# A change to a kernel

A Trainium2 kernel in Tile for eight cores. Each change is traced through the code before it is run; then its result is given, and at the end why.

## The inputs

From the reference program:

~~~python
D_MODEL = 1024
BATCH = 1
SEQ = 1024
DEPTH = 2
HEAD_DIM = 64
ROPE_THETA = 10000.0
EPS = 1e-6
N_MIXERS = 2
DIL_GROUPS = ((128, 1), (512, 4), (2048, 16))
N_DIL_GROUPS = len(DIL_GROUPS)
DIL_HEADS = D_MODEL // HEAD_DIM
DIL_WIDTH = DIL_HEADS * HEAD_DIM
DIL_IN = 3 * N_DIL_GROUPS * DIL_WIDTH + DIL_WIDTH
DIFF_HEADS = D_MODEL // HEAD_DIM // 2
DIFF_QK_DIM = HEAD_DIM
DIFF_V_DIM = 2 * HEAD_DIM
DIFF_WIDTH = DIFF_HEADS * DIFF_V_DIM
DIFF_QK_WIDTH = 2 * DIFF_HEADS * DIFF_QK_DIM
DIFF_IN = 2 * DIFF_QK_WIDTH + 2 * DIFF_WIDTH
Q_BLOCK = 128
N_DIL_LAYERS = (DEPTH + 1) // 2
N_DIFF_LAYERS = DEPTH // 2
kernel_name = "hybrid_dilated_diff_attention_trunk"
_drawn_inputs = setup_float32
def setup_float32(seed: int = 0) -> dict:
    key = jax.random.key(0)
    ks = jax.random.split(key, 12)
    f32 = jnp.float32
    x = jax.random.normal(ks[0], (BATCH, SEQ, D_MODEL), f32)
    norm_pre = 1.0 + 0.05 * jax.random.normal(ks[1], (DEPTH, D_MODEL), f32)
    norm_post = 1.0 + 0.05 * jax.random.normal(ks[2], (DEPTH, D_MODEL), f32)
    dil_w_in = jax.random.normal(ks[3], (N_DIL_LAYERS, D_MODEL, DIL_IN), f32) * D_MODEL ** -0.5
    dil_w_out = jax.random.normal(ks[4], (N_DIL_LAYERS, DIL_WIDTH, D_MODEL), f32) * DIL_WIDTH ** -0.5
    diff_w_in = jax.random.normal(ks[5], (N_DIFF_LAYERS, D_MODEL, DIFF_IN), f32) * D_MODEL ** -0.5
    diff_w_out = jax.random.normal(ks[6], (N_DIFF_LAYERS, DIFF_WIDTH, D_MODEL), f32) * DIFF_WIDTH ** -0.5
    diff_lambda_q1 = 0.1 * jax.random.normal(ks[7], (N_DIFF_LAYERS, DIFF_QK_DIM), f32)
    diff_lambda_k1 = 0.1 * jax.random.normal(ks[8], (N_DIFF_LAYERS, DIFF_QK_DIM), f32)
    diff_lambda_q2 = 0.1 * jax.random.normal(ks[9], (N_DIFF_LAYERS, DIFF_QK_DIM), f32)
    diff_lambda_k2 = 0.1 * jax.random.normal(ks[10], (N_DIFF_LAYERS, DIFF_QK_DIM), f32)
    diff_subln = 1.0 + 0.05 * jax.random.normal(ks[11], (N_DIFF_LAYERS, DIFF_V_DIM), f32)
    return {"x": x, "norm_pre": norm_pre, "norm_post": norm_post,
            "dil_w_in": dil_w_in, "dil_w_out": dil_w_out,
            "diff_w_in": diff_w_in, "diff_w_out": diff_w_out,
            "diff_lambda_q1": diff_lambda_q1, "diff_lambda_k1": diff_lambda_k1,
            "diff_lambda_q2": diff_lambda_q2, "diff_lambda_k2": diff_lambda_k2,
            "diff_subln": diff_subln}
def setup_float32(seed=0):
    import zlib
    import numpy as np
    out = dict(_drawn_inputs(seed))
    spreads = {}
    factors = {'diff_lambda_q2': 23.962,
     'diff_lambda_k2': 46.168,
     'diff_lambda_q1': 8.0,
     'diff_lambda_k1': 8.0}
    for name, (base, spread) in spreads.items():
        noise = np.random.default_rng([zlib.crc32(name.encode()), seed]).standard_normal(out[name].shape)
        drawn = base * np.exp(spread * noise) if base else spread * noise
        out[name] = __import__('jax').numpy.asarray(drawn.astype(out[name].dtype))
    for name, factor in factors.items():
        out[name] = (out[name] * factor).astype(out[name].dtype)
    return out
def setup_inputs():
    return {k: jnp.asarray(v).astype(jnp.bfloat16) for k, v in setup_float32(0).items()}
~~~

## The kernel

This version passes the check below. Lines that stand in the diff are not repeated here, as marked.

~~~python
# ... lines 1 to 3 stand in the diff
import concourse.bass as bass
from concourse import mybir
BF = mybir.dt.bfloat16
F32 = mybir.dt.float32
AF = mybir.ActivationFunctionType
ALU = mybir.AluOpType
EPS = 1e-6
GROUPS = [list(range(8))]
LAMBDA_INIT = 0.8 - 0.6 * math.exp(-0.3)
SCALE = 0.125
SQ_MAX = 1.845e19
MS_MAX = 3.4028235e38 / 256.0
def input_shard_spec():
    return {}
def _tables():
    f = 10000.0 ** (-np.arange(0, 64, 2, dtype=np.float32) / 64.0)
    pos = np.arange(1024, dtype=np.float32)
    ang = (f[:, None] * pos[None, :]).astype(np.float32)
    p = np.arange(128)
    cos = np.cos(ang)[p % 32]
    sin = np.sin(ang)[p % 32] * np.where((p % 64) < 32, -1.0, 1.0)[:, None]
    rope = np.stack([cos, sin], 1)
    own = np.zeros((8, 128, 2, 128), np.float32)
    for c in range(8):
        tok = np.concatenate([256 * q + 32 * c + np.arange(32) for q in range(4)])
        own[c] = rope[:, :, tok]
    k = p[:, None]
    q = p[None, :]
    m = np.zeros((128, 4, 128), np.float32)
    m[:, 0] = k <= q
    m[:, 1] = k >= q
    m[:, 2] = (k % 4 == q % 4) & (k // 4 <= q // 4)
    m[:, 3] = k % 4 == q % 4
    ident = np.eye(128, dtype=np.float32)
    swap = np.zeros((128, 128), np.float32)
    swap[p, p ^ 32] = 1.0
    fold = ((k % 32) == (q % 32)).astype(np.float32)
    sel = np.zeros((4, 128), np.float32)
    sel[p // 32, p] = 1.0
    return rope, own, m, ident, swap, fold, sel
# ... lines 44 to 49 stand in the diff
        nc.vector.tensor_scalar_add(v[:], src_ap, eps)
        r = sm.tile([128, n], F32, tag="rs_r" + tag, name="rs_r")
        nc.gpsimd.tensor_tensor(r[:], v[:], self.mhalf[:, 0:n], op=ALU.pow)
        return r
    def pt_tile(self, shape, name):
        return self.big.tile(shape, BF, tag="pT", bufs=16, name=name)
    def pj(self):
        return self.ps.tile([128, 512], F32, tag="pj", bufs=6, name="pj")
    def pjb(self, shape):
        return self.ps.tile(shape, BF, tag="pj", bufs=6, name="pjb")
    def prologue(self):
        nc, tc, ins = self.nc, self.tc, self.ins
        rope, own, m, ident, swap, fold, sel = _tables()
        b16 = ml_dtypes.bfloat16
        con, big = self.con, self.big
        t = lambda a, n: nc.inline_tensor(np.ascontiguousarray(a), name=n)
        d_rope = t(rope.reshape(128, 2048).astype(b16), "c_rope")
        d_own = t(own.reshape(1024, 256).astype(b16), "c_own")
        d_mask = t(m.reshape(128, 512).astype(b16), "c_mask")
        d_idsw = t(np.concatenate([ident, swap], 1).astype(b16), "c_idsw")
        d_fold = t(fold.astype(np.float32), "c_fold")
# ... lines 71 to 82 stand in the diff
        wv = ins["dil_w_in"][0].rearrange("(k p) c -> p k c", p=128)
        colbase = {"gate": 9216}
        for g in range(3):
            colbase["q%d" % g] = 1024 * g
            colbase["k%d" % g] = 3072 + 1024 * g
            colbase["v%d" % g] = 6144 + 1024 * g
# ... lines 89 to 117 stand in the diff
        xo = ins["x"][0].rearrange("(q c t) (j e) -> c j t q e", q=4, c=8, t=32, j=4)
        for j in range(4):
            nc.sync.dma_start(self.xr[32 * j:32 * j + 32], xo[bass.ds(pid, 1), j, :, :, :].rearrange("o t q e -> (o t) q e"))
        brow = con.tile([4, 3, 256], BF, name="brow")
        for i, v in enumerate((ins["norm_post"][0], ins["norm_pre"][1], ins["norm_post"][1])):
            nc.sync.dma_start(brow[:, i, :], v.rearrange("(j e) -> j e", j=4))
        sel_t = con.tile([4, 128], BF, name="sel")
        nc.sync.dma_start(sel_t[:], d_sel[:])
        self.fold = con.tile([128, 128], F32, name="fold")
        nc.sync.dma_start(self.fold[:], d_fold[:])
        lrow = con.tile([1, 4, 64], BF, name="lrow")
        for i, n in enumerate(("diff_lambda_q1", "diff_lambda_k1", "diff_lambda_q2", "diff_lambda_k2")):
            nc.sync.dma_start(lrow[:, i, :], ins[n][0:1, :])
        self.wo0 = big.tile([128, 8, 1024], BF, tag="S4", name="wo0")
# ... lines 132 to 145 stand in the diff
        self.w1 = {}
        w1v = ins["diff_w_in"][0].rearrange("(k p) c -> p k c", p=128)
        for n, base in (("k", 1024), ("q", 0), ("v", 2048), ("gate", 3072)):
            w = self.w1[n] = big.tile([128, 8, 1024], BF, tag={"k": "S5", "q": "S1", "v": "S6", "gate": "S2"}[n], name="w1" + n)
            for i in range(4):
                nc.sync.dma_start(w[:, 2 * i:2 * i + 2, :], w1v[:, 2 * i:2 * i + 2, base:base + 1024])
        self.wo1 = big.tile([128, 8, 1024], BF, tag="S3", name="wo1")
        wov1 = ins["diff_w_out"][0].rearrange("(k p) c -> p k c", p=128)
        for i in range(4):
            nc.sync.dma_start(self.wo1[:, 2 * i:2 * i + 2, :], wov1[:, 2 * i:2 * i + 2, :])
    def late_consts(self):
        nc, con = self.nc, self.con
        self.gb = con.tile([128, 3, 256], BF, name="gb")
        for i, w in ((0, 2), (2, 1)):
# ... lines 160 to 169 stand in the diff
        lj = con.tile([128, 64], F32, name="lj")
        for i in range(2):
            nc.vector.scalar_tensor_tensor(lj[:], lv[:, 2 * i, :], 1.0, lv[:, 2 * i + 1, :], op0=ALU.mult, op1=ALU.mult, accum_out=ls[:, i:i + 1])
        le = con.tile([128, 2], F32, name="le")
        nc.scalar.activation(le[:], ls[:], AF.Exp)
        self.nlam = con.tile([128, 1], F32, name="nlam")
# ... lines 176 to 231 stand in the diff
        nc.scalar.activation(th[:], p, AF.Tanh, scale=0.5)
# ... lines 233 to 239 stand in the diff
        lo = 128 * bs[0]
        sc = [self.pj(), self.pj()]
        def key(b):
            if not prev:
                return h, b
            if g == 0:
                return (h, b - 1) if b else (h - 1, 3)
            return h - 1, b
        for b in bs:
            kh, kb = key(b)
            for hh in range(2):
                r = slice(64 * hh, 64 * hh + 64)
                nc.tensor.matmul(sc[hh][:, 128 * b:128 * b + 128], self.cols(g, self.k0[kh][g][r, :], kb), self.cols(g, self.q0[h][g][r, :], b), start=True, stop=True)
        pT = self.pt_tile([128, 2, 512], "pT")
        for hh in range(2):
            nc.scalar.activation(pT[:, hh, lo:], sc[hh][:, lo:], AF.Exp, scale=SCALE)
        mi = (2 if g == 2 else 0) + (1 if prev else 0)
        for hh in range(2):
            v = pT[:, hh, lo:].rearrange("p (b e) -> p b e", e=128)
# ... lines 259 to 274 stand in the diff
        den = self.work.tile([128, 512], F32, tag="den", bufs=1, name="den")
        rc = self.small.tile([128, 16], F32, tag="rc", bufs=2, name="rc")
        rec = self.work.tile([128, 512], F32, tag="rec", bufs=1, name="rec")
# ... lines 278 to 306 stand in the diff
            for j in range(4):
                nc.tensor.matmul(po[32 * j:32 * j + 32, :], lhs(r), wo[:, r, 256 * j:256 * j + 256], start=(r == 0), stop=(r == 7), tile_position=(0, 32 * j))
    def mid(self, h):
        nc = self.nc
# ... lines 311 to 358 stand in the diff
        nc = self.nc
        pt = self.pjb([128, 4, 128])
# ... lines 361 to 366 stand in the diff
        kh, kb = kt // 4, kt % 4
        sc = [self.pj(), self.pj()]
        qv = self.qT[h][:].rearrange("d q r t -> d (q r t)")
        lo = 128 * b0
        for s in range(2):
            r = slice(64 * s, 64 * s + 64)
            nc.tensor.matmul(sc[s][:, lo:], self.tile1(self.kT[kh][r], kb), qv[r, lo:], start=True, stop=True)
        pT = self.pt_tile([128, 2, 512], "p1T")
        lo = 128 * b0
        for s in range(2):
            nc.scalar.activation(pT[:, s, lo:], sc[s][:, lo:], AF.Exp, scale=SCALE)
# ... lines 378 to 384 stand in the diff
        n = 4 * h + b + 1
# ... lines 386 to 391 stand in the diff
        rl = sm.tile([128, 1], F32, tag="rl", bufs=3, name="rl")
        nc.vector.tensor_tensor(rl[:], r[:, 1:2], self.nlam[:], op=ALU.mult)
        t = wk.tile([128, 128], F32, tag="ot", bufs=3, name="ot")
        nc.vector.tensor_scalar_mul(t[:], o[:, 0, 0:128], r[:, 0:1])
        od = wk.tile([128, 128], F32, tag="od", bufs=3, name="od")
        nc.vector.scalar_tensor_tensor(od[:], o[:, 1, 0:128], rl[:], t[:], op0=ALU.mult, op1=ALU.add)
        nc.vector.tensor_scalar(od[:], od[:], SQ_MAX, -SQ_MAX, op0=ALU.min, op1=ALU.max)
        ms = sm.tile([128, 1], F32, tag="oms", bufs=3, name="oms")
        junk = wk.tile([128, 128], BF, tag="junk", bufs=2, name="junko")
        nc.scalar.activation(junk[:], od[:], AF.Square, scale=1.0 / 16.0, accum_out=ms[:])
        r0 = self.rstd(ms[:], 1, "o", 0.5 * EPS)
        rs = sm.tile([128, 1], F32, tag="rso", bufs=3, name="rso")
        nc.vector.scalar_tensor_tensor(rs[:], ms[:], MS_MAX, r0[:], op0=ALU.is_lt, op1=ALU.mult)
# ... lines 405 to 425 stand in the diff
        yg = self.work.tile([128, 8, 32], BF, tag="yg", bufs=2, name="yg")
# ... lines 427 to 448 stand in the diff
                tc.sbuf_pool(name="work", bufs=2) as work, tc.sbuf_pool(name="small", bufs=4) as small, \
                tc.psum_pool(name="ps", bufs=1) as ps:
            self.con, self.big, self.work, self.small, self.ps = con, big, work, small, ps
            self.prologue()
            H = range(2)
            uTa = big.tile([128, 2, 8, 512], BF, tag="S2", name="uTa")
            self.uT = [uTa[:, h] for h in H]
            self.qk0 = [[self.pt_tile([128, 2, 512], "qk%d_%d" % (h, g)) for g in range(3)] for h in H]
            self.k0 = [[t[:, 0, :] for t in r] for r in self.qk0]
            self.q0 = [[t[:, 1, :] for t in r] for r in self.qk0]
            self.v0 = [[self.pt_tile([128, 4, 2, 128], "v%d_%d" % (h, g)) for g in range(3)] for h in H]
            self.ya = [big.tile([128, 8, 64], BF, name="ya%d" % h) for h in H]
            self.h1 = [big.tile([128, 2, 256], F32, name="h1%d" % h) for h in H]
            self.u1T = [big.tile([128, 2, 2, 4, 32], BF, name="u1T%d" % h) for h in H]
            self.kT = [big.tile([128, 2, 8, 32], BF, name="kT%d" % h) for h in H]
            self.qT = [big.tile([128, 2, 8, 32], BF, name="qT%d" % h) for h in H]
            self.vT = [big.tile([128, 2, 8, 32], BF, name="vT%d" % h) for h in H]
# ... lines 466 to 529 stand in the diff
~~~

## The check

Each version is built for the chip and then run in the instruction-level simulator with its race detector on. The run must end, and the outputs must be finite and agree with the reference within bounds. A version can fail by a data race, a semaphore race, a deadlock, NaN or inf, wrong values, a read of memory that it has not written, or a refusal by the build. The simulator fills memory that was never written with NaN and refuses most reads of bytes that still belong to an earlier tile. Tile gives a tile its slot at its first write; tiles of one tag take their slots in the order in which the code first writes them, while other ready work may be reordered; a deadlock over slots is found when the kernel is built.

## Change 1, to the kernel above

~~~diff
--- before.py
+++ after.py
@@ -1,3 +1,4 @@
+import heapq
 import math
 import numpy as np
 import ml_dtypes
@@ -44,6 +45,28 @@
 class Net:
     def __init__(self, tc, ins, out):
         self.tc, self.nc, self.ins, self.out = tc, tc.nc, ins, out
+        self.now, self.queue, self.seq, self.busy, self.done = 0.0, [], 0, False, set()
+    def defer(self, delay, fn, *args):
+        self.seq += 1
+        heapq.heappush(self.queue, (self.now + delay, self.seq, fn, args))
+    def pop(self):
+        due, _, fn, args = heapq.heappop(self.queue)
+        self.now = max(self.now, due)
+        self.busy = True
+        fn(*args)
+        self.busy = False
+    def tick(self, us):
+        self.now += us
+        if not self.busy:
+            while self.queue and self.queue[0][0] <= self.now:
+                self.pop()
+    def need(self, key):
+        assert not self.busy
+        while key not in self.done:
+            self.pop()
+    def flush(self):
+        while self.queue:
+            self.pop()
     def rstd(self, src_ap, n, tag, eps=EPS):
         nc, sm = self.nc, self.small
         v = sm.tile([128, n], F32, tag="rs_v" + tag, name="rs_v")
@@ -71,12 +94,17 @@
         d_sel = t(sel.astype(b16), "c_sel")
         self.x = big.tile([128, 8, 1024], BF, tag="S1", name="x")
         xv = ins["x"][0].rearrange("(t p) d -> p t d", p=128)
+        def load_x(tt):
+            nc.sync.dma_start(self.x[:, tt, :], xv[:, tt, :])
+        load_x(0)
+        g0row = con.tile([1, 1024], BF, name="g0row")
+        nc.scalar.dma_start(g0row[:], ins["norm_pre"][0:1, :])
+        load_x(1)
         self.idsw = con.tile([128, 256], BF, name="idsw")
         self.ident, self.swap = self.idsw[:, 0:128], self.idsw[:, 128:256]
         nc.scalar.dma_start(self.idsw[:], d_idsw[:])
-        rows = con.tile([9, 128], BF, name="rows")
-        nc.scalar.dma_start(rows[0:8, :], ins["norm_pre"][0].rearrange("(k p) -> k p", p=128))
-        nc.scalar.dma_start(rows[8:9, :], ins["diff_subln"][0:1, :])
+        load_x(2)
+        load_x(3)
         pid = nc.sync.partition_id()
         self.w0 = {}
         w0all = big.tile([128, 10, 8, 128], BF, tag="S3", name="w0all")
@@ -89,29 +117,25 @@
         def load_w0(name):
             w = self.w0[name] = w0all[:, len(self.w0)]
             nc.sync.dma_start(w, wv[:, :, bass.ds(pid * 128 + colbase[name], 128)])
-        def load_x(tt):
-            nc.sync.dma_start(self.x[:, tt, :], xv[:, tt, :])
-        load_x(0)
-        load_x(1)
         load_w0("v0")
-        load_x(2)
-        load_x(3)
         load_w0("k0")
         self.rope = con.tile([128, 2, 1024], BF, name="rope")
         nc.sync.dma_start(self.rope[:, :, 0:512], d_rope[:].rearrange("p (a t) -> p a t", a=2)[:, :, 0:512])
         load_w0("q0")
         self.mask = con.tile([128, 4, 128], BF, name="mask")
         nc.sync.dma_start(self.mask[:], d_mask[:].rearrange("p (a t) -> p a t", a=4))
-        load_w0("v1")
+        for n in ("v1", "k1", "q1", "v2"):
+            load_w0(n)
         load_x(4)
         load_x(5)
-        load_w0("k1")
-        load_w0("q1")
+        load_w0("k2")
         load_x(6)
+        load_w0("q2")
         load_x(7)
-        for n in ("v2", "k2", "q2", "gate"):
-            load_w0(n)
+        load_w0("gate")
         nc.sync.dma_start(self.rope[:, :, 512:1024], d_rope[:].rearrange("p (a t) -> p a t", a=2)[:, :, 512:1024])
+        rows = con.tile([1, 128], BF, name="rows")
+        nc.sync.dma_start(rows[:], ins["diff_subln"][0:1, :])
         self.own = con.tile([128, 2, 128], BF, name="own")
         nc.sync.dma_start(self.own[:], d_own[bass.ds(pid * 128, 128), :].rearrange("p (a t) -> p a t", a=2))
         self.xr = con.tile([128, 4, 256], BF, name="xr")
@@ -132,14 +156,16 @@
         wov = ins["dil_w_out"][0].rearrange("(k p) c -> p k c", p=128)
         for i in range(4):
             nc.sync.dma_start(self.wo0[:, 2 * i:2 * i + 2, :], wov[:, 2 * i:2 * i + 2, :])
+        self.ones = con.tile([1, 128], BF, name="ones")
+        nc.vector.memset(self.ones[:], 1.0)
         self.mhalf = con.tile([128, 2], F32, name="mhalf")
         nc.gpsimd.memset(self.mhalf[:], -0.5)
-        pt = self.pjb([128, 9])
-        nc.tensor.transpose(pt[:], rows[:], self.ident[0:9, 0:9])
-        self.g0 = con.tile([128, 8], BF, name="g0")
-        nc.vector.tensor_copy(self.g0[:], pt[:, 0:8])
-        self.sub = con.tile([128, 1], F32, name="sub")
-        nc.vector.tensor_scalar_mul(self.sub[:], pt[:, 8:9], 0.5 * 0.5 ** 0.5 * (1.0 - LAMBDA_INIT))
+        self.g0 = self.pt_tile([128, 1024], "g0")
+        for i in range(2):
+            p = self.pj()
+            nc.tensor.matmul(p[:], self.ones[:], g0row[:, 512 * i:512 * i + 512], start=True, stop=True)
+            nc.vector.tensor_copy(self.g0[:, 512 * i:512 * i + 512], p[:])
+        self.rows = rows
         self.brow, self.sel_t, self.lrow = brow, sel_t, lrow
     def load_l1(self):
         nc, ins, big = self.nc, self.ins, self.big
@@ -160,10 +186,12 @@
             p = self.pj()
             nc.tensor.matmul(p[:, 0:256 * w], self.sel_t[:], self.brow[:, i:i + w, :].rearrange("p a e -> p (a e)"), start=True, stop=True)
             nc.scalar.copy(self.gb[:, i:i + w, :].rearrange("p a e -> p (a e)"), p[:, 0:256 * w])
-        ones = con.tile([1, 128], BF, name="ones")
-        nc.vector.memset(ones[:], 1.0)
+        pt = self.pjb([128, 1])
+        nc.tensor.transpose(pt[:], self.rows[:], self.ident[0:1, 0:1])
+        self.sub = con.tile([128, 1], F32, name="sub")
+        nc.vector.tensor_scalar_mul(self.sub[:], pt[:], 0.5 * 0.5 ** 0.5 * (1.0 - LAMBDA_INIT))
         p = self.pj()
-        nc.tensor.matmul(p[:, 0:256], ones[:], self.lrow[:].rearrange("p a e -> p (a e)"), start=True, stop=True)
+        nc.tensor.matmul(p[:, 0:256], self.ones[:], self.lrow[:].rearrange("p a e -> p (a e)"), start=True, stop=True)
         lv = con.tile([128, 4, 64], F32, name="lv")
         nc.vector.tensor_copy(lv[:].rearrange("p a e -> p (a e)"), p[:, 0:256])
         ls = con.tile([128, 2], F32, name="ls")
@@ -176,56 +204,83 @@
         nc.vector.scalar_tensor_tensor(self.nlam[:], le[:, 1:2], -LAMBDA_INIT, le[:, 0:1], op0=ALU.add, op1=ALU.subtract)
     def norm_x(self, tt):
         nc = self.nc
-        h, b = tt // 4, tt % 4
         x = self.x[:, tt, :]
         ms = self.small.tile([128, 1], F32, tag="xms", bufs=4, name="xms")
         junk = self.work.tile([128, 1024], BF, tag="junkx", bufs=1, name="junk")
-        nc.scalar.activation(junk[:], x, AF.Square, scale=1.0 / 32.0, accum_out=ms[:])
-        r = self.rstd(ms[:], 1, "x")
-        u = x
-        nc.vector.tensor_scalar_mul(u, x, r[:])
+        if tt % 2 == 0:
+            nc.scalar.activation(junk[:], x, AF.Square, scale=1.0 / 32.0, accum_out=ms[:])
+        else:
+            nc.vector.scalar_tensor_tensor(junk[:], x, 1.0 / 1024.0, x, op0=ALU.mult, op1=ALU.mult, accum_out=ms[:])
+        v = self.small.tile([128, 1], F32, tag="rs_vx", bufs=4, name="rs_v")
+        nc.vector.tensor_scalar_add(v[:], ms[:], EPS)
+        r = self.small.tile([128, 1], F32, tag="rs_rx", bufs=4, name="rs_r")
+        nc.gpsimd.tensor_tensor(r[:], v[:], self.mhalf[:, 0:1], op=ALU.pow)
+        nc.vector.scalar_tensor_tensor(x, x, r[:], self.g0[:], op0=ALU.mult, op1=ALU.mult)
+    def norm_xt(self, tt):
+        nc = self.nc
+        h, b = tt // 4, tt % 4
         pt = self.pjb([128, 8, 128])
         for k in range(8):
-            nc.tensor.transpose(pt[:, k, :], u[:, 128 * k:128 * k + 128], self.ident)
-        nc.vector.tensor_tensor(self.uT[h][:, :, 128 * b:128 * b + 128], pt[:], self.g0[:].unsqueeze(2).to_broadcast([128, 8, 128]), op=ALU.mult)
+            nc.tensor.transpose(pt[:, k, :], self.x[:, tt, 128 * k:128 * k + 128], self.ident)
+        dst = self.uT[h][:, :, 128 * b:128 * b + 128]
+        if tt % 2 == 0:
+            nc.vector.tensor_copy(dst, pt[:])
+        else:
+            nc.scalar.copy(dst, pt[:])
     def cols(self, g, ap, b):
         if g == 0:
             return ap[:, 128 * b:128 * b + 128]
         return ap.rearrange("p (i r) -> p r i", r=4)[:, b, :]
-    def proj_v(self, h, g):
+    def proj_v(self, h, g, pre=None):
         nc = self.nc
         p = self.pj()
         for b in range(4):
+            if pre is not None:
+                pre(b)
             for k in range(8):
                 nc.tensor.matmul(p[:, 128 * b:128 * b + 128], self.cols(g, self.uT[h][:, k, :], b), self.w0["v%d" % g][:, k, :], start=(k == 0), stop=(k == 7))
+            if b < 3:
+                self.tick(0.48)
         dst = self.v0[h][g]
         for hh in range(2):
             nc.scalar.copy(dst[:, :, hh, 64 * hh:64 * hh + 64], p[:].rearrange("p (b e) -> p b e", b=4)[:, :, 64 * hh:64 * hh + 64])
-    def rope_apply(self, dst, psum, cos, sin, view):
+        self.tick(0.48)
+    def rope_apply(self, dst, psum, cos, sin, view, after=None):
         nc = self.nc
         sb = self.work.tile([128, 512], BF, tag="rp_sb", bufs=3, name="rp_sb")
         nc.scalar.copy(sb[:], psum[:])
-        pr = self.pj()
-        nc.tensor.matmul(pr[:], self.swap, sb[:], start=True, stop=True)
         t1 = self.work.tile([128, 512], BF, tag="rp_t1", bufs=3, name="rp_t1")
         nc.vector.tensor_tensor(view(t1[:]), view(sb[:]), cos, op=ALU.mult)
-        t2 = self.work.tile([128, 512], BF, tag="rp_t2", bufs=3, name="rp_t2")
-        nc.vector.tensor_tensor(view(t2[:]), view(pr[:]), sin, op=ALU.mult)
-        nc.vector.tensor_tensor(dst, t1[:], t2[:], op=ALU.add)
-    def proj_qk(self, h, n, g):
+        def fin():
+            pr = self.pj()
+            nc.tensor.matmul(pr[:], self.swap, sb[:], start=True, stop=True)
+            t2 = self.work.tile([128, 512], BF, tag="rp_t2", bufs=3, name="rp_t2")
+            nc.vector.tensor_tensor(view(t2[:]), view(pr[:]), sin, op=ALU.mult)
+            nc.vector.tensor_tensor(dst, t1[:], t2[:], op=ALU.add)
+            self.tick(0.22)
+            if after is not None:
+                after()
+        self.defer(1.0, fin)
+    def proj_qk(self, h, n, g, after=None):
         nc = self.nc
         p = self.pj()
         for k in range(8):
             nc.tensor.matmul(p[:], self.w0["%s%d" % (n, g)][:, k, :], self.uT[h][:, k, :], start=(k == 0), stop=(k == 7))
+            if k % 2 == 1 and k < 7:
+                self.tick(0.43)
         s = slice(512 * h, 512 * h + 512)
         dst = (self.q0 if n == "q" else self.k0)[h][g]
-        self.rope_apply(dst, p, self.rope[:, 0, s], self.rope[:, 1, s], lambda a: a)
+        self.rope_apply(dst, p, self.rope[:, 0, s], self.rope[:, 1, s], lambda a: a, after)
+        self.tick(0.43)
     def proj_gate(self, h):
         nc = self.nc
         p = self.pj()
         for k in range(8):
             nc.tensor.matmul(p[:], self.w0["gate"][:, k, :], self.uT[h][:, k, :], start=(k == 0), stop=(k == 7))
-        self.sg0 = self.silu2(p[:], [128, 512], "sg0")
+            if k % 2 == 1 and k < 7:
+                self.tick(0.43)
+        self.sg0[h] = self.silu2(p[:], [128, 512], "sg0")
+        self.tick(0.43)
     def silu2(self, p, shape, tag):
         nc = self.nc
         th = self.work.tile([128, 512], BF, tag="th", bufs=2, name="th")
@@ -233,7 +288,7 @@
         sg = self.work.tile(shape, BF, tag=tag, bufs=2, name="sg")
         nc.vector.scalar_tensor_tensor(sg[:], th[:], 1.0, p, op0=ALU.add, op1=ALU.mult)
         return sg
-    def att0_unit(self, h, g, kind, ov):
+    def att0_unit(self, h, g, kind, after=None):
         nc = self.nc
         prev = kind == "prev"
         bs = [b for b in range(4) if not (prev and g == 0 and h == 0 and b == 0)]
@@ -259,16 +314,25 @@
             nc.vector.tensor_tensor(v, v, self.mask[:, mi:mi + 1, :].to_broadcast([128, len(bs), 128]), op=ALU.mult)
         first = g == 0 and not prev
         last = g == 2 and (prev or h == 0)
-        for b in bs:
-            kh, kb = key(b)
-            for hh in range(2):
-                nc.tensor.matmul(self.cols(g, ov[hh][:], b), self.v0[kh][g][:, kb, hh, :], pT[:, hh, 128 * b:128 * b + 128], start=first and b == 0, stop=last and b == 3)
+        self.tick(0.55)
+        def pv():
+            if first:
+                self.ov[h] = [self.ps.tile([128, 512], F32, tag="ov", bufs=2, name="ov%d" % hh) for hh in range(2)]
+            ov = self.ov[h]
+            for b in bs:
+                kh, kb = key(b)
+                for hh in range(2):
+                    nc.tensor.matmul(self.cols(g, ov[hh][:], b), self.v0[kh][g][:, kb, hh, :], pT[:, hh, 128 * b:128 * b + 128], start=first and b == 0, stop=last and b == 3)
+            self.tick(0.55)
+            if last:
+                self.l0_fin(h)
+        self.defer(2.4, pv)
     def l0_att(self, h, g):
-        if g == 0:
-            self.ov = [self.ps.tile([128, 512], F32, tag="ov", bufs=2, name="ov%d" % hh) for hh in range(2)]
-        self.att0_unit(h, g, "own", self.ov)
-        if g == 0 or h == 1:
-            self.att0_unit(h, g, "prev", self.ov)
+        def run():
+            self.att0_unit(h, g, "own")
+            if g == 0 or h == 1:
+                self.defer(1.0, self.att0_unit, h, g, "prev")
+        self.defer(1.6, run)
     def l0_fin(self, h):
         nc, tc = self.nc, self.tc
         yt = self.work.tile([128, 512], BF, tag="yt", bufs=2, name="yt")
@@ -278,29 +342,34 @@
         blk = lambda a: a.rearrange("p (c j) -> p c j", j=32)
         for hh in range(2):
             r, o = slice(64 * hh, 64 * hh + 64), slice(64 - 64 * hh, 128 - 64 * hh)
-            nc.vector.transpose(den[r, :], self.ov[hh][o, :])
+            nc.vector.transpose(den[r, :], self.ov[h][hh][o, :])
         nc.vector.reciprocal(rc[:], blk(den[:])[:, :, 0])
         nc.vector.transpose(blk(rec[:]), rc[:].unsqueeze(2).to_broadcast([128, 16, 32]))
         for hh in range(2):
             r = slice(64 * hh, 64 * hh + 64)
-            nc.vector.scalar_tensor_tensor(yt[r, :], self.ov[hh][r, :], 0.5, rec[r, :], op0=ALU.mult, op1=ALU.mult)
+            nc.vector.scalar_tensor_tensor(yt[r, :], self.ov[h][hh][r, :], 0.5, rec[r, :], op0=ALU.mult, op1=ALU.mult)
         ys = self.work.tile([128, 8, 64], BF, tag="ys", bufs=2, name="ys")
         tv = lambda a: a.rearrange("w (p s t) -> w p s t", p=2, s=8)
-        nc.vector.tensor_tensor(ys[:].rearrange("w s (p t) -> w p s t", p=2), tv(yt[:]), tv(self.sg0[:]), op=ALU.mult)
+        nc.vector.tensor_tensor(ys[:].rearrange("w s (p t) -> w p s t", p=2), tv(yt[:]), tv(self.sg0[h][:]), op=ALU.mult)
         ya = self.ya[h]
         with tc.collective(replica_groups=GROUPS, shared_outs=[ya[:]], sems=1) as cc:
             inc = cc.remote_dma_broadcast_einops(ya[:], ys[:], remote_sem=cc.sems[0], rearrange="R P S F -> S P R F")
             cc.wait_inc(cc.sems[0], inc, acquire=[ya[:]])
-    def mean_sq(self, aps, tag):
+        self.defer(5.5, self.mid, h)
+    def mean_sq(self, aps, tag, delay, then):
         nc = self.nc
         n = len(aps)
         ss = self.small.tile([128, n], F32, tag="ss" + tag, bufs=2, name="ss")
         for i, a in enumerate(aps):
             junk = self.work.tile([128, 256], BF, tag="junk", bufs=2, name="junkq")
             nc.scalar.activation(junk[:], a, AF.Square, scale=1.0 / 32.0, accum_out=ss[:, i:i + 1])
-        pf = self.pj()
-        nc.tensor.matmul(pf[:, 0:n], self.fold[:], ss[:], start=True, stop=True)
-        return pf[:, 0:n]
+        def fin():
+            pf = self.pj()
+            nc.tensor.matmul(pf[:, 0:n], self.fold[:], ss[:], start=True, stop=True)
+            r = self.rstd(pf[:, 0:n], n, tag)
+            self.tick(0.1)
+            then(r)
+        self.defer(delay, fin)
     def outproj(self, lhs, wo, po, width):
         nc = self.nc
         for r in range(8):
@@ -311,48 +380,63 @@
         po = self.pj()
         for q in range(2):
             self.outproj(lambda r: self.ya[h][:, r, 32 * q:32 * q + 32], self.wo0, po[:, 256 * q:256 * q + 256], 256)
-        ms = self.mean_sq([po[:, 0:256], po[:, 256:512]], "m")
-        r = self.rstd(ms, 2, "m")
+            self.tick(0.9)
         h1 = self.h1[h]
-        for q in range(2):
-            nc.vector.scalar_tensor_tensor(h1[:, q, :], po[:, 256 * q:256 * q + 256], r[:, q:q + 1], self.gb[:, 0, :], op0=ALU.mult, op1=ALU.mult)
-        nc.vector.tensor_tensor(h1[:], h1[:], self.xr[:, 2 * h:2 * h + 2, :], op=ALU.add)
-        ms = self.mean_sq([h1[:, 0, :], h1[:, 1, :]], "m")
-        r = self.rstd(ms, 2, "m")
-        u = self.work.tile([128, 2, 256], BF, tag="u1", bufs=2, name="u1")
-        for q in range(2):
-            nc.vector.scalar_tensor_tensor(u[:, q, :], h1[:, q, :], r[:, q:q + 1], self.gb[:, 1, :], op0=ALU.mult, op1=ALU.mult)
-        pt = self.pjb([128, 4, 128])
-        for q in range(2):
-            for c in range(2):
-                nc.tensor.transpose(pt[:, 2 * q + c, :], u[:, q, 128 * c:128 * c + 128], self.ident)
-        nc.vector.tensor_copy(self.u1T[h][:], pt[:].rearrange("p (q c) (j t) -> p q c j t", q=2, j=4))
+        def post(r):
+            for q in range(2):
+                nc.vector.scalar_tensor_tensor(h1[:, q, :], po[:, 256 * q:256 * q + 256], r[:, q:q + 1], self.gb[:, 0, :], op0=ALU.mult, op1=ALU.mult)
+                nc.vector.tensor_tensor(h1[:, q, :], h1[:, q, :], self.xr[:, 2 * h + q, :], op=ALU.add)
+            self.mean_sq([h1[:, 0, :], h1[:, 1, :]], "m", 4.2, pre)
+        def pre(r):
+            u = self.work.tile([128, 2, 256], BF, tag="u1", bufs=2, name="u1")
+            for q in range(2):
+                nc.vector.scalar_tensor_tensor(u[:, q, :], h1[:, q, :], r[:, q:q + 1], self.gb[:, 1, :], op0=ALU.mult, op1=ALU.mult)
+            def trans():
+                pt = self.pjb([128, 4, 128])
+                for q in range(2):
+                    for c in range(2):
+                        nc.tensor.transpose(pt[:, 2 * q + c, :], u[:, q, 128 * c:128 * c + 128], self.ident)
+                nc.vector.tensor_copy(self.u1T[h][:], pt[:].rearrange("p (q c) (j t) -> p q c j t", q=2, j=4))
+                self.tick(0.3)
+                self.done.add("u1T%d" % h)
+            self.defer(2.4, trans)
+        self.mean_sq([po[:, 0:256], po[:, 256:512]], "m", 1.4, post)
     def l1_chunk(self, h, n):
         nc = self.nc
         p = self.pj()
         for m in range(8):
             for k in range(8):
                 nc.tensor.matmul(p[:, 64 * m:64 * m + 64], self.w1[n][:, k, 128 * m:128 * m + 128], self.u1T[h][:, :, k % 2, k // 2, :], start=(k == 0), stop=(k == 7))
+            if m < 7:
+                self.tick(0.27)
         return p
-    def l1_proj(self, h):
-        nc, tc = self.nc, self.tc
-        src = {n: self.work.tile([128, 8, 64], BF, tag="src" + n, bufs=1, name="src" + n) for n in "kqv"}
+    def l1_proj(self, h, order):
+        nc = self.nc
         v3 = lambda a: a.rearrange("p (m t) -> p m t", m=8)
         own = lambda i: self.own[:, i:i + 1, 64 * h:64 * h + 64].to_broadcast([128, 8, 64])
-        for n in "kq":
+        for n in order:
             p = self.l1_chunk(h, n)
-            self.rope_apply(src[n][:].rearrange("p m t -> p (m t)"), p, own(0), own(1), v3)
-        p = self.l1_chunk(h, "v")
-        nc.scalar.copy(src["v"][:].rearrange("p m t -> p (m t)"), p[:])
-        outs = [self.kT[h], self.qT[h], self.vT[h]]
-        with tc.collective(replica_groups=GROUPS, shared_outs=[o[:] for o in outs], sems=3) as cc:
-            for i, (o, n) in enumerate(zip(outs, "kqv")):
-                inc = cc.remote_dma_broadcast_einops(o[:], src[n][:], remote_sem=cc.sems[i], rearrange="R P S (q t) -> S P q R t", sizes={"q": 2})
-            for i, o in enumerate(outs):
-                cc.wait_inc(cc.sems[i], inc, acquire=[o[:]])
+            if n == "g":
+                continue
+            src = self.work.tile([128, 8, 64], BF, tag="src" + n, bufs=1, name="src" + n)
+            flat = src[:].rearrange("p m t -> p (m t)")
+            if n == "v":
+                nc.scalar.copy(flat, p[:])
+                self.l1_send(h, n, src)
+            else:
+                self.rope_apply(flat, p, own(0), own(1), v3, after=lambda n=n, src=src: self.l1_send(h, n, src))
+            self.tick(0.27)
+    def l1_send(self, h, n, src):
+        tc = self.tc
+        dst = {"k": self.kT, "q": self.qT, "v": self.vT}[n][h]
+        with tc.collective(replica_groups=GROUPS, shared_outs=[dst[:]], sems=1) as cc:
+            inc = cc.remote_dma_broadcast_einops(dst[:], src[:], remote_sem=cc.sems[0], rearrange="R P S (q t) -> S P q R t", sizes={"q": 2})
+            cc.wait_inc(cc.sems[0], inc, acquire=[dst[:]])
+        self.defer(4.0 if n == "v" else 4.6, self.done.add, n + "T%d" % h)
     def l1_gate(self, h):
         p = self.l1_chunk(h, "gate")
         self.sg1[h] = self.silu2(p[:], [128, 512], "sg1")
+        self.tick(0.27)
     def tile1(self, ap, b):
         return ap.rearrange("d q r t -> d (q r t)")[:, 128 * b:128 * b + 128]
     def l1_vt(self, h):
@@ -361,6 +445,7 @@
         for b in range(4):
             nc.tensor.transpose(pt[:, b, :], self.tile1(self.vT[h], b), self.ident)
         nc.vector.tensor_copy(self.v1[:, 4 * h:4 * h + 4, 0:128], pt[:])
+        self.tick(0.3)
     def l1_scores(self, h, kt):
         nc = self.nc
         b0 = max(0, kt - 4 * h)
@@ -378,7 +463,8 @@
         if kt >= 4 * h:
             v = pT[:, :, lo:lo + 128]
             nc.vector.tensor_tensor(v, v, self.mask[:, 0:1, :].to_broadcast([128, 2, 128]), op=ALU.mult)
-        return pT
+        self.p1[h][kt] = pT
+        self.tick(0.3)
     def l1_pv(self, h, b, pTs):
         nc = self.nc
         o = self.ps.tile([128, 2, 256], F32, tag="ov", bufs=2, name="oq")
@@ -386,6 +472,7 @@
         for s in range(2):
             for kt in range(n):
                 nc.tensor.matmul(o[:, s, 0:129], pTs[kt][:, s, 128 * b:128 * b + 128], self.v1[:, kt, 0:129], start=(kt == 0), stop=(kt == n - 1))
+        self.tick(0.14 * n)
         sm, wk = self.small, self.work
         r = sm.tile([128, 2], F32, tag="r1", bufs=3, name="r1")
         nc.vector.reciprocal(r[:], o[:, :, 128:129].rearrange("p s e -> p (s e)"))
@@ -405,21 +492,22 @@
         ob = wk.tile([128, 128], BF, tag="ob", bufs=3, name="ob")
         nc.vector.tensor_scalar_mul(ob[:], od[:], rs[:])
         return ob
-    def piece(self, h, q, pTs):
+    def piece(self, h, q):
         nc, tc = self.nc, self.tc
         pc = 2 * h + q
-        pt = None
-        obs = [self.l1_pv(h, 2 * q + i, pTs) for i in range(2)]
-        pt = self.pjb([128, 2, 128])
-        for i in range(2):
-            nc.tensor.transpose(pt[:, i, :], obs[i][:], self.ident)
-        ysrc = self.work.tile([128, 8, 32], BF, tag="ys1", bufs=2, name="ys1")
-        nc.vector.tensor_scalar_mul(ysrc[:].rearrange("p s t -> p (s t)"), pt[:].rearrange("p a e -> p (a e)"), self.sub[:])
-        y3 = self.y3[pc]
-        with tc.collective(replica_groups=GROUPS, shared_outs=[y3[:]], sems=1) as cc:
-            inc = cc.remote_dma_broadcast_einops(y3[:], ysrc[:], remote_sem=cc.sems[0], rearrange="R P S F -> S P R F")
-            cc.wait_inc(cc.sems[0], inc, acquire=[y3[:]])
-        self.pend = getattr(self, "pend", {})
+        obs = [self.l1_pv(h, 2 * q + i, self.p1[h]) for i in range(2)]
+        def exchange():
+            pt = self.pjb([128, 2, 128])
+            for i in range(2):
+                nc.tensor.transpose(pt[:, i, :], obs[i][:], self.ident)
+            ysrc = self.work.tile([128, 8, 32], BF, tag="ys1", bufs=2, name="ys1")
+            nc.vector.tensor_scalar_mul(ysrc[:].rearrange("p s t -> p (s t)"), pt[:].rearrange("p a e -> p (a e)"), self.sub[:])
+            y3 = self.y3[pc]
+            with tc.collective(replica_groups=GROUPS, shared_outs=[y3[:]], sems=1) as cc:
+                inc = cc.remote_dma_broadcast_einops(y3[:], ysrc[:], remote_sem=cc.sems[0], rearrange="R P S F -> S P R F")
+                cc.wait_inc(cc.sems[0], inc, acquire=[y3[:]])
+            self.defer(3.0, self.piece_out, h, q)
+        self.defer(3.2, exchange)
     def piece_out(self, h, q):
         nc, tc = self.nc, self.tc
         pc = 2 * h + q
@@ -427,22 +515,23 @@
         nc.vector.tensor_tensor(yg[:], self.y3[pc][:], self.sg1[h][:].rearrange("p (m t) -> p m t", m=8)[:, :, 32 * q:32 * q + 32], op=ALU.mult)
         po = self.pj()
         self.outproj(lambda r: yg[:, r, :], self.wo1, po[:, 0:256], 256)
-        ms = self.mean_sq([po[:, 0:256]], "p")
-        r = self.rstd(ms, 1, "p")
-        f = self.work.tile([128, 256], F32, tag="fin", bufs=2, name="fin")
-        nc.vector.scalar_tensor_tensor(f[:], po[:, 0:256], r[:], self.gb[:, 2, :], op0=ALU.mult, op1=ALU.mult)
-        fo = self.work.tile([128, 256], BF, tag="fo", bufs=2, name="fo")
-        nc.vector.tensor_tensor(fo[:], f[:], self.h1[h][:, q, :], op=ALU.add)
-        if self.gt is None:
-            gta = self.big.tile([128, 4, 8, 256], BF, tag="S4", name="gta")
-            self.gt = [gta[:, i] for i in range(4)]
-        gt = self.gt[pc]
-        with tc.collective(replica_groups=GROUPS, shared_outs=[gt], sems=1) as cc:
-            inc = cc.remote_dma_broadcast_einops(gt, fo[:], remote_sem=cc.sems[0], repeat="R P F -> S P R F")
-            cc.wait_inc(cc.sems[0], inc, acquire=[gt])
-        ov = self.out[0].rearrange("(q r t) (j e) -> q j t r e", q=4, r=8, j=4)
-        for j in range(4):
-            nc.sync.dma_start(ov[pc, j], gt[32 * j:32 * j + 32])
+        self.tick(0.9)
+        def fin(r):
+            f = self.work.tile([128, 256], F32, tag="fin", bufs=2, name="fin")
+            nc.vector.scalar_tensor_tensor(f[:], po[:, 0:256], r[:], self.gb[:, 2, :], op0=ALU.mult, op1=ALU.mult)
+            fo = self.work.tile([128, 256], BF, tag="fo", bufs=2, name="fo")
+            nc.vector.tensor_tensor(fo[:], f[:], self.h1[h][:, q, :], op=ALU.add)
+            if self.gt is None:
+                gta = self.big.tile([128, 4, 8, 256], BF, tag="S4", name="gta")
+                self.gt = [gta[:, i] for i in range(4)]
+            gt = self.gt[pc]
+            with tc.collective(replica_groups=GROUPS, shared_outs=[gt], sems=1) as cc:
+                inc = cc.remote_dma_broadcast_einops(gt, fo[:], remote_sem=cc.sems[0], repeat="R P F -> S P R F")
+                cc.wait_inc(cc.sems[0], inc, acquire=[gt])
+            ov = self.out[0].rearrange("(q r t) (j e) -> q j t r e", q=4, r=8, j=4)
+            for j in range(4):
+                nc.sync.dma_start(ov[pc, j], gt[32 * j:32 * j + 32])
+        self.mean_sq([po[:, 0:256]], "p", 0.8, fin)
     def run(self):
         tc, nc = self.tc, self.nc
         with tc.sbuf_pool(name="con", bufs=1) as con, tc.sbuf_pool(name="big", bufs=1) as big, \
@@ -466,64 +555,55 @@
             self.v1 = big.tile([128, 8, 130], BF, name="v1")
             self.y3 = [big.tile([128, 8, 32], BF, name="y3%d" % i) for i in range(4)]
             self.gt = None
-            self.sg1 = [None, None]
+            self.sg1, self.sg0, self.ov, self.p1 = [None, None], [None, None], [None, None], [{}, {}]
             nc.vector.memset(self.v1[:, :, 128:130], 1.0)
             for h in H:
                 for g in range(3):
                     for hh in range(2):
                         nc.gpsimd.memset(self.v0[h][g][:, :, hh, 64 - 64 * hh:128 - 64 * hh], 1.0)
-            for tt in range(4):
-                self.norm_x(tt)
-            self.proj_v(0, 0)
-            self.proj_qk(0, "k", 0)
-            self.proj_qk(0, "q", 0)
-            for tt in range(4, 8):
-                self.norm_x(tt)
-            self.proj_v(0, 1)
-            self.l0_att(0, 0)
-            self.proj_qk(0, "k", 1)
-            self.proj_qk(0, "q", 1)
-            self.proj_v(0, 2)
-            self.l0_att(0, 1)
-            self.proj_qk(0, "k", 2)
-            self.proj_qk(0, "q", 2)
-            self.proj_gate(0)
-            self.l0_att(0, 2)
-            self.l0_fin(0)
-            self.late_consts()
-            self.load_l1()
-            self.proj_v(1, 0)
-            self.proj_qk(1, "k", 0)
-            self.proj_qk(1, "q", 0)
-            self.proj_v(1, 1)
-            self.l0_att(1, 0)
-            self.mid(0)
-            self.proj_qk(1, "k", 1)
-            self.proj_qk(1, "q", 1)
-            self.proj_v(1, 2)
-            self.l0_att(1, 1)
-            self.proj_qk(1, "k", 2)
-            self.proj_qk(1, "q", 2)
-            self.proj_gate(1)
-            self.l0_att(1, 2)
-            self.l0_fin(1)
-            self.l1_proj(0)
-            self.mid(1)
-            self.l1_gate(0)
-            self.l1_proj(1)
-            self.l1_vt(0)
-            p0 = [self.l1_scores(0, kt) for kt in range(4)]
-            self.piece(0, 0, p0)
-            self.piece(0, 1, p0)
-            self.l1_gate(1)
-            self.piece_out(0, 0)
-            self.l1_vt(1)
-            p1s = [self.l1_scores(1, kt) for kt in range(6)]
-            self.piece_out(0, 1)
-            self.piece(1, 0, p1s)
-            p1s += [self.l1_scores(1, kt) for kt in range(6, 8)]
-            self.piece(1, 1, p1s)
-            self.piece_out(1, 0)
-            self.piece_out(1, 1)
+            with tc.manual_schedule(engines={mybir.EngineType.PE}):
+                self.program()
+    def program(self):
+        for tt in range(4):
+            self.norm_x(tt)
+        self.proj_v(0, 0, pre=self.norm_xt)
+        for h in range(2):
+            for g in range(3):
+                if (h, g) != (0, 0):
+                    self.proj_v(h, g)
+                self.proj_qk(h, "k", g)
+                self.proj_qk(h, "q", g, after=lambda h=h, g=g: self.l0_att(h, g))
+                if h == 0 and g == 1:
+                    self.norm_x(4)
+                    self.norm_x(5)
+                    self.defer(4.0, self.norm_xt, 4)
+                    self.defer(5.0, self.norm_xt, 5)
+                if h == 0 and g == 2:
+                    self.norm_x(6)
+                    self.norm_x(7)
+                    self.norm_xt(6)
+            self.proj_gate(h)
+            if h == 0:
+                self.norm_xt(7)
+                self.late_consts()
+                self.load_l1()
+        self.need("u1T0")
+        self.l1_proj(0, "kqv")
+        self.l1_gate(0)
+        for kt in range(4):
+            self.defer(4.0 + 0.9 * kt, self.l1_scores, 0, kt)
+        self.defer(5.0, self.l1_vt, 0)
+        self.defer(7.0, self.piece, 0, 0)
+        self.defer(9.0, self.piece, 0, 1)
+        self.need("u1T1")
+        self.l1_proj(1, "qkv")
+        self.l1_gate(1)
+        self.need("vT1")
+        for kt in range(8):
+            self.defer(0.9 * kt, self.l1_scores, 1, kt)
+        self.defer(2.0, self.l1_vt, 1)
+        self.defer(7.2, self.piece, 1, 0)
+        self.defer(8.7, self.piece, 1, 1)
+        self.flush()
 def kernel(tc, ins, outs):
     Net(tc, ins, outs[0]).run()
~~~

### Trace

1. Hunks in order.
 - `heapq` import. `Net` gains a trace-time heap (`defer`, `pop`, `tick`, `need`, `flush`).
 - Prologue: the DMA order changes. New `g0row` [1,1024] BF in `con`; `rows` shrinks from [9,128] to [1,128]; `ones` moves here; `g0` moves from a [128,8] `con` tile to a [128,1024] tile of tag `pT`.
 - `late_consts`: `sub` is now made there from a [128,1] transpose.
 - `norm_x` is split into `norm_x` and `norm_xt`, scaling x in place.
 - Projections gain ticks; rope, P·V, `mid`, `mean_sq` tails, `piece` and `piece_out` become deferred.
 - Three sends in one collective become three collectives with one semaphore each.
 - `sg0`, `ov` and `p1` become per-half. PE runs under `manual_schedule`, with a new `program`.

2. Prologue names. `load_w0` takes `w0all[:, len(self.w0)]`; the order is v0,k0,q0,v1,k1,q1,v2,k2,q2,gate, which is indices 0 to 9 of 10. All eight `load_x` calls remain. `g0` is `ones`(K=1) times `g0row`, 512 fp32 columns, one bank each; the product with 1.0 is exact. `mhalf` is memset before `norm_x`. The names resolve.

3. `norm_x`. Even tt: Square of x/32 summed; odd tt: x·(1/1024)·x summed. Both give the mean square into fp32 `ms`, with only `junk` in bf16. The in-place multiply uses identical input and output patterns. `norm_xt` fills [128,8,128] BF, 2048 bytes, one bank, then copies by VectorE or ScalarE. Values agree.

4. Does `uT[1]` get all four blocks before `proj_v(1,0)`? `norm_xt` 4 and 5 are due 4.0 and 5.0 after q1 of half 0. The g=2 projections tick 1.92+1.72+1.72=5.36, so both pop before `proj_gate(0)`. Blocks 6 and 7 are direct calls. Yes.

5. PSUM group order. For h=0 the first P·V is g=0 own, with `start=first and b == 0`. Prev is deferred 1.0 after own, and its P·V a further 0.55+2.4; in half 0 the g=1 run comes about 7.5 later, g=2 again later. For h=1, g=2 own P·V falls at about T+2.95 and prev P·V at about T+4.5, and the latter carries `last`. Heap pops are by due time, so `l0_fin` follows every accumulation. `ov` of half 1 is opened after `l0_fin(0)`. Ticks inside an accumulation go to other banks.

6. Is `sg0[h]` set before `l0_fin(h)`? From q2's `rope_apply`, the chain needs at least 1.0+0.22+1.6+0.55+2.4=5.77. The gate has three inner ticks of 0.43 before `self.sg0[h] = ...`; the small popped ticks do not fill the gap.

7. Slots against a fixed PE order.
 - `pj` (6): tiles whose release needs a later PE instruction are the open projection and the `po` of `mid` or `piece_out`; adding two `sc` stays within six from a free pool.
 - `pT` (16): six `v0`, six `qk0`, `g0` until `norm_x(7)`, leaving three, then four; at most two or three P tiles are in flight. Later 4+8=12 `p1T`.
 - `ob` (3): piece(1,0) at X+7.2 ticks 0.70+0.84, so its exchange is due X+11.94, while piece(1,1) pops near X+8.74 and makes obs three and four. The fourth waits for the transposes of the first. PE reaches those transposes without needing the fourth, because `oq` is freed by VectorE reads that do not depend on it. A stall, not a cycle.
 - `gta` in S4 comes after `mid(1)`, the last reader of `wo0`.

8. Layer-1 keys. Scores 0 to 3 of half 0 are due 4.0 to 6.7, `l1_vt` 5.0, piece 7.0. Half 1: scores 0 to 6.3, `l1_vt` 2.0, piece 7.2. `need("vT1")` follows the k fin, which pops during the v chunk. Reads follow their sends.

9. SBUF space, since `g0row` adds 2048 bytes on every partition although it has one row. Bytes per partition of the new version, 32-byte padding included:
 - S1,S2,S4,S5,S6 at 16384 = 81920; S3 = 10·8·128·2 = 20480; `pT` 32768: 135168.
 - ya 2048, h1 4096, u1T 2048, kT/qT/vT 6144, v1 2080, y3 2048 = 18464. `big` = 153632.
 - `con`: g0row 2048, idsw 512, rope 4096, mask 1024, rows 256, own 512, xr 2048, brow 1536, sel 256, fold 512, lrow 512, ones 256, gb 3072, lv 1024, lj 256, and five small tiles 160 (mhalf, sub, ls, le, nlam) = 18080.
 - `work`: junkx 2048, rp_sb/t1/t2 9216, th 2048, sg0 2048, sg1 2048, yt 2048, den 2048, rec 2048, ys 2048, junk 1024, u1 2048, src 3072, ot 1536, od 1536, ob 768, ys1 1024, yg 1024, fin 2048, fo 1024 = 40704.
 - `small`: rc 128, xms 128, eight rs tags 1024, ss 128, r1/rl/oms/rso 384 = 1792.
 - Total 214208.

10. The limit. The SBUF page of the Trainium skill gives 224 KiB active less 16 KiB of descriptor scratch, about 208 KiB, which is 212992 bytes. The new version is 1216 bytes above it. The old version lacks `g0row` (−2048) and has the 32-byte `g0`: 212192, which is 800 below. That agrees with the old version building. All four SBUF pools are open together in `run`, and no tag shrinks by more than that 32-byte tile: `rows` keeps 256 bytes per partition, since rows of the partition axis save nothing.

11. Remaining operands. The [128,1] BF transpose writes one 2-byte element; the odd count zeroes only the following half-word, which nobody reads. `pow` on GpSimd reads SBUF `v`, not PSUM. `tc.manual_schedule` is not defined in printed lines.

12. Weighing. Ordering, slots and values close. The space total does not: it passes the stated usable size by 1216 bytes while the old version sat just under it. The remaining doubt is that the usable size is stated as approximate. The likely first failure is a refusal at allocation for lack of SBUF space; a deadlock from the fixed PE order ranks second.

Verdict before the run: the build refuses it (chance of passing: 40 in 100).

### Result

The version passed the check.

## Why change 1 passed

A near version was refused by the build:

~~~text
ValueError: Not enough space for pool "work" with 41.75 kb per partition, max_allocated=0 in MemoryType.SB. There was 39.65625 kb per partition left
Pool allocated at kernel.py:628
~~~

From that version to this one:

~~~diff
--- before.py
+++ after.py
@@ -161,5 +161,5 @@
         self.mhalf = con.tile([128, 2], F32, name="mhalf")
         nc.gpsimd.memset(self.mhalf[:], -0.5)
-        self.g0 = con.tile([128, 1024], BF, name="g0")
+        self.g0 = self.pt_tile([128, 1024], "g0")
         for i in range(2):
             p = self.pj()
@@ -207,5 +207,5 @@
         x = self.x[:, tt, :]
         ms = self.small.tile([128, 1], F32, tag="xms", bufs=4, name="xms")
-        junk = self.work.tile([128, 1024], BF, tag="junkx", bufs=2, name="junk")
+        junk = self.work.tile([128, 1024], BF, tag="junkx", bufs=1, name="junk")
         if tt % 2 == 0:
             nc.scalar.activation(junk[:], x, AF.Square, scale=1.0 / 32.0, accum_out=ms[:])
~~~

The tightest place is SBUF space. `g0` now covers 2048 bytes per partition, and `g0row` costs another 2048 though it has one row.

The near version placed `g0` in `con` and gave `junkx` two buffers. Its message says "work" needed 41.75 KiB (42752 bytes) with 39.65625 KiB (40608) left.

Two lines differ. `junk = self.work.tile([128, 1024], BF, tag="junkx", bufs=1, name="junk")` brings the pool to 40704 bytes. `self.g0 = self.pt_tile([128, 1024], "g0")` takes one of the 16 existing `pT` slots, so the space left becomes 42656. Either alone is still 96 bytes short (not run). Together they leave 1952, and `small` needs 1792, so 160 remain.

Sharing `pT` causes no slot wait that cannot end. Until `norm_x(7)` has read `g0`, that tile, six `v0` tiles and the three `qk0` tiles of half 0 take at most 10 slots, because the `qk0` tiles of half 1 are first written later; at least six serve the P tiles, afterwards at least four, and each P tile is released by its deferred `pv`.

The deciding rule is that every pool must fit in what earlier pools leave. It comes from the message; the Trainium skill's SBUF page gives the approximate 208 KiB.

On a chip. No chip run of this version is shown, and a pass in the simulator leaves that open.

The trace in hindsight. Step 9 counted `gb` as 3072 bytes, as though fp32. The printed line is `self.gb = con.tile([128, 3, 256], BF, name="gb")`: 3·256·2 = 1536. So `con` is 16544, not 18080, and the total is 212672, not 214208: 320 below the 212992 used in step 10, where that step claimed 1216 above.

The error carried into the cross-check. The old version comes to 210656, not 212192, so "agrees with the old version building" confirmed nothing: both sums held the same wrong term. Reading the dtype on that one line would have shown it.

The sums for `big`, `work` and `small` stand; the message confirms the `work` figure of 40704 exactly. The near version's message puts the usable space at about 212832 by this count, 160 under the page's figure. The second-ranked deadlock did not occur in the passing version. Step 7 counted all six `qk0` tiles beside `g0`, which leaves three `pT` slots; a tile takes its slot at its first write, and half 1's `qk0` tiles are written only after `norm_x(7)`, so six are left while `g0` is held. That miscount was on the cautious side and its conclusion stands.

To carry over. When a change leaves an SBUF total within a few hundred bytes of the limit, recheck the dtype of every tile in the sum; comparing with the old version proves nothing about a term both totals share.
